# A change to a kernel

A Trainium2 kernel in raw Bass. Each change is traced through the code before it is run; then its result is given, and at the end why.

## The inputs

From the reference program:

~~~python
D_MODEL = 1024
BATCH = 1
SEQ = 512
DEPTH = 1
HEAD_DIM = 64
A_HEADS = 8
A_KV = 2
A_GROUP = A_HEADS // A_KV
A_WINDOW = 128
B_HEADS = 8
B_KV = 2
B_GROUP = B_HEADS // B_KV
CMP_LEN = 32
CMP_STRIDE = 16
CMP_HIDDEN = 256
SLC_LEN = 64
SLC_TOPK = 16
B_WINDOW = 512
Q_BLOCK = 128
REL_BUCKETS = 32
REL_MAX_EXACT = 16
REL_MAX_DIST = 128
PEER_HEADS = 8
PEER_KEYS = 128
PEER_EXPERTS = PEER_KEYS * PEER_KEYS
PEER_QDIM = 256
PEER_HALF = PEER_QDIM // 2
PEER_TOPK = 16
PEER_CHUNK = 128
PLE_DIM = 256
EPS = 1e-6
A_QW = A_HEADS * HEAD_DIM
A_KVW = A_KV * HEAD_DIM
B_QW = B_HEADS * HEAD_DIM
B_KVW = B_KV * HEAD_DIM
IN_SPLIT_SIZES = (A_QW, A_KVW, A_KVW, B_QW, B_KVW, B_KVW, B_KVW, B_KVW, B_KVW, B_KVW, 3 * B_HEADS, 2 * D_MODEL)
IN_COLS = sum(IN_SPLIT_SIZES)
kernel_name = "hybrid_swa_nsa_peer_block"
_drawn_inputs = setup_inputs
def setup_inputs(seed: int = 0) -> dict:
    key = jax.random.key(seed)
    ks = jax.random.split(key, 32)
    f32 = jnp.float32
    def nrm(k, shape, scale):
        return jax.random.normal(k, shape, f32) * scale
    L, D = DEPTH, D_MODEL
    return {
        'x': nrm(ks[0], (BATCH, SEQ, D), 1.0),
        'p': nrm(ks[1], (DEPTH, BATCH, SEQ, PLE_DIM), 1.0),
        'g_mix': 1.0 + nrm(ks[2], (L, D), 0.05),
        'w_in': nrm(ks[3], (L, D, IN_COLS), D ** -0.5),
        'a_sink': nrm(ks[4], (L, A_KV, A_GROUP), 0.5),
        'rel_bias': nrm(ks[5], (REL_BUCKETS, A_HEADS + B_HEADS), 0.5),
        'cmp_pos': nrm(ks[6], (L, CMP_LEN, HEAD_DIM), 0.1),
        'cmp_k_w1': nrm(ks[7], (L, CMP_LEN * HEAD_DIM, CMP_HIDDEN), (CMP_LEN * HEAD_DIM) ** -0.5),
        'cmp_k_w2': nrm(ks[8], (L, CMP_HIDDEN, HEAD_DIM), CMP_HIDDEN ** -0.5),
        'cmp_v_w1': nrm(ks[9], (L, CMP_LEN * HEAD_DIM, CMP_HIDDEN), (CMP_LEN * HEAD_DIM) ** -0.5),
        'cmp_v_w2': nrm(ks[10], (L, CMP_HIDDEN, HEAD_DIM), CMP_HIDDEN ** -0.5),
        'w_up_a': nrm(ks[11], (L, A_QW, D), A_QW ** -0.5),
        'w_up_b': nrm(ks[12], (L, B_QW, D), B_QW ** -0.5),
        'w_o': nrm(ks[13], (L, D, D), D ** -0.5),
        'g_ffn': 1.0 + nrm(ks[14], (L, D), 0.05),
        'peer_wq': nrm(ks[15], (L, D, PEER_HEADS * PEER_QDIM), D ** -0.5),
        'peer_k1': nrm(ks[16], (L, PEER_KEYS, PEER_HALF), PEER_HALF ** -0.5),
        'peer_k2': nrm(ks[17], (L, PEER_KEYS, PEER_HALF), PEER_HALF ** -0.5),
        'peer_u': nrm(ks[18], (L, PEER_EXPERTS, D), D ** -0.5),
        'peer_v': nrm(ks[19], (L, PEER_EXPERTS, D), 0.5),
        'g_ple': 1.0 + nrm(ks[20], (L, D), 0.05),
        'w_ple_gate': nrm(ks[21], (L, D, D), D ** -0.5),
        'w_ple': nrm(ks[22], (L, PLE_DIM, D), PLE_DIM ** -0.5),
        'g_final': 1.0 + nrm(ks[23], (D,), 0.05),
    }
def setup_inputs(seed=0):
    import zlib
    import numpy as np
    out = dict(_drawn_inputs(seed))
    spreads = {}
    factors = {'a_sink': 6.374, 'g_ple': 6.548}
    for name, (base, spread) in spreads.items():
        noise = np.random.default_rng([zlib.crc32(name.encode()), seed]).standard_normal(out[name].shape)
        drawn = base * np.exp(spread * noise) if base else spread * noise
        out[name] = __import__('jax').numpy.asarray(drawn.astype(out[name].dtype))
    for name, factor in factors.items():
        out[name] = (out[name] * factor).astype(out[name].dtype)
    return out
~~~

## The kernel

This version passes the check below. Parts that the changes do not touch are left out, as marked.

~~~python
import math
from contextlib import ExitStack
import numpy as np
import concourse.bass as bass
from concourse import mybir
D = 1024
S = 512
P = 128
TILES = S // P
KC = D // P
HALF = 512
DH = 64
HEADS = 8
GROUPS = 2
REP = HEADS // GROUPS
BUCKETS, MAX_EXACT, MAX_DIST = 32, 16, 128
CMP_LEN, CMP_STRIDE, CMP_HID = 32, 16, 256
NCMP = S // CMP_STRIDE - CMP_LEN // CMP_STRIDE + 1
LPAIR = CMP_LEN // 2
PK = 128
PH = 8
TK = 16
COLS = PH * TK
# ... lines 24 to 37 left out
NAT_COLS = 3 * 128 + 24
# ... lines 39 to 50 left out
RING = 5
SLOTS = 8
NG = 2
DT = (TILES - NG) * P
CHUNKS = PK
# ... lines 56 to 63 stand in the diff
    out = np.zeros((BUCKETS + 1, width), np.float32)
    for y in range(width):
        dist = y - (P - 1)
        if dist < 0:
            out[BUCKETS, y] = 1.0
# ... lines 69 to 75 left out
def build(nc, a, out):
    f32, i32, u32 = mybir.dt.float32, mybir.dt.int32, mybir.dt.uint32
    ALU, ACT, AX = mybir.AluOpType, mybir.ActivationFunctionType, mybir.AxisListType
    V, T, A, G = nc.vector, nc.tensor, nc.scalar, nc.gpsimd
    ctx = ExitStack()
    with ctx:
        def sb(name, shape, dt=f32):
            return ctx.enter_context(nc.sbuf_tensor(name, shape, dt))
        def sem(name):
            return ctx.enter_context(nc.semaphore(name))
        ident = sb("ident", [P, P])
        iota = sb("iota", [P, P])
        small = sb("small", [P, 8 + 8 + CMP_LEN + 8 + 256 + 256])
# ... lines 89 to 93 left out
        eidx = sb("eidx", [P, NG * COLS], i32)
        gate = sb("gate", [P, NG * COLS])
        stat = sb("stat", [P, 64])
        dots = sb("dots", [P, NG, COLS])
        wts = sb("wts", [P, NG, COLS])
        relb = sb("relb", [BUCKETS + 1, 2 * HEADS])
        epsc = sb("epsc", [P, 1])
        candno = sb("candno", [P, NCAND])
        ARENA = 50176
        ar = sb("arena", [P, ARENA])
        def place(start, shape, dt=None):
            n = int(np.prod(shape))
            assert start + n <= ARENA, (start, shape)
            v = ar[:, start:start + n]
            if dt is not None:
                v = v.bitcast(dt)
            if len(shape) == 2:
                v = v.rearrange("p (a b) -> p a b", a=shape[0])
            if len(shape) == 3:
                v = v.rearrange("p (a b c) -> p a b c", a=shape[0], b=shape[1])
            return v, start + n
        XS, ODD, SRG = 40960, 45056, 46080
        H2 = 32768
        SL = H2 + 2 * D
        xs, _ = place(XS, [TILES, D])
        ring, _ = place(ODD, [RING, D])
        odd, _ = place(ODD, [D])
        stream, end = place(SRG, [SRING, D])
        assert end == ARENA
        early, _ = place(SL, [TILES, D])
        slots = [place(SL + i * D, [D])[0] for i in range(SLOTS - 2)] + [xs[:, t, :] for t in range(NG, TILES)]
        assert SL + (SLOTS - 2) * D <= XS
        vslots = slots[:SLOTS - 2] + [place(H2 + i * D, [D])[0] for i in range(2)]
        def row_slot(n):
            return (slots if n < NG * COLS else vslots)[n % SLOTS]
        at = 0
        hT, at = place(at, [KC, S])
        oT, at = place(at, [2, REP, S])
        qk, at = place(at, [11, S])
        vn, at = place(at, [TILES, NAT_COLS])
        gsig, at = place(at, [TILES, 24])
        biasB, at = place(at, [HEADS, S])
        biasA, at = place(at, [HEADS, 2 * P])
        rbias, _ = place(at, [S + P])
        sw, at = place(at, [3, REP, S])
        pts, at = place(at, [4, S])
        gT, at = place(at, [2, 2, GROUPS * NCMP])
        kcT, at = place(at, [NCMP])
        vcs, at = place(at, [GROUPS, DH])
        cmask, at = place(at, [TILES, NCMP])
        mx, at = place(at, [32, REP])
        nm, at = place(at, [32, REP])
        den, at = place(at, [32, REP])
        rcp, at = place(at, [32, REP])
        scl, at = place(at, [32, REP])
        esk, at = place(at, [32, REP])
        cm, cme = place(at, [2, LPAIR, GROUPS * NCMP])
        gz, at = place(at, [2, KC, 2 * HT])
        assert cme <= SL and at <= XS
        mixed, _ = place(0, [CHUNKS, DT])
# ... lines 154 to 157 left out
        scr_0, _ = place(12288, [D])
        gffn, _ = place(13312, [D])
        mT, _ = place(64 * DT, [KC, S])
        s12 = [s12_0, s12_1]
        ra = 64 * DT
        for t in range(2, TILES):
            v, ra = place(ra, [2 * PH, PK])
            s12.append(v)
        assert ra == 64 * DT + KC * S
        hn = [None] * TILES
        for t in (2, 3, 0):
            hn[t], ra = place(ra, [D])
        scr = hn[0]
# ... lines 171 to 178 left out
        assert ra <= 112 * DT
        hn[1], _ = place(120 * DT, [D])
        h2T1, h2e = place(H2, [KC, HT])
        assert h2e == SL
        tops, ra = place(120 * DT - 1808, [PH, TK])
# ... lines 184 to 186 left out
        gdif, ra = place(ra, [TILES, COLS])
        gsum, ra = place(ra, [PH])
        grec, ra = place(ra, [PH])
        first, ra = place(ra, [2, COLS])
# ... lines 191 to 201 stand in the diff
        gfin, ta = place(ta, [D])
        tT, ta = place(ta, [2, KC, P])
        tsig, ta = place(ta, [2, D])
        tjunk, ta = place(ta, [D])
        assert ta <= 68 * DT
        hot, _ = place(0, [S + P])
# ... lines 208 to 216 stand in the diff
        mask_row_set = sem("mask_row_set")
        block_loaded = [sem(f"block_loaded{i}") for i in range(RING)]
        wo_block_used = sem("wo_block_used")
        pool_consts_set = sem("pool_consts_set")
# ... lines 221 to 261 left out
        experts_known = sem("experts_known")
        row_gathered = [sem(f"row_gathered{b}") for b in range(SLOTS)]
        row_used = sem("row_used")
        rows_stashed = sem("rows_stashed")
        rows_back = sem("rows_back")
        stream_loaded = [sem(f"stream_loaded{i}") for i in range(SRING)]
        split_ready = sem("split_ready")
        dense_gates_ready = sem("dense_gates_ready")
        picks_turned = sem("picks_turned")
        picks_out = sem("picks_out")
        dense_scores = sem("dense_scores")
        dense_gelu = sem("dense_gelu")
        hot1_ready = sem("hot1_ready")
        hot2_ready = sem("hot2_ready")
# ... lines 276 to 281 stand in the diff
        weights_ready = sem("weights_ready")
        dot_rows_ready = sem("dot_rows_ready")
        sum_out = sem("sum_out")
        tail_rms = sem("tail_rms")
# ... lines 286 to 296 left out
        BATCH = [(n, rh, br) for n in range(TILES) for rh in range(PAIR) for br in range(4)]
# ... lines 298 to 309 left out
        def stream_used(i):
            return (dense_scores, i + 1) if i < CHUNKS else (values_made, i - CHUNKS + 1)
        def used_up(b):
# ... lines 313 to 316 left out
            if b < B_MG:
                return proj_ready, ZT + TILES
# ... lines 319 to 331 left out
        def packed(b):
            if b < B_UP1:
                return b
            if b < B_WQ0:
                return B_UP0 + b - B_UP1
            if b < B_WO1:
                return B_UP1 + b - B_WQ0
# ... lines 339 to 348 stand in the diff
        def _(sp):
            for t in range(TILES):
                sp.dma_start(xs[:, t, :], a["x"][t * P:(t + 1) * P, :]).then_inc(x_loaded[t], 16)
            sp.dma_start(small[:, :], a["small"]).then_inc(consts_loaded, 16)
            sp.dma_start(relb[0:BUCKETS, :], a["rel_bias"]).then_inc(rel_loaded, 16)
            sp.dma_start(hot[:, :], a["hot"]).then_inc(rel_loaded, 16)
            for b in range(NBLK):
                if b >= RING:
                    sp.wait_ge(*used_up(b - RING))
                sp.dma_start(ring[:, b % RING, :], a["wpack"][packed(b), :, :]).then_inc(block_loaded[b % RING], 16)
                if b == 0:
                    sp.wait_ge(bias_rows_out, 1)
                    sp.dma_start(rdram, rbias[0:2 * HEADS, :]).then_inc(bias_rows_stored, 16)
                    sp.wait_ge(bias_rows_stored, 16)
                    for h in range(2 * HEADS):
                        w = 2 * P if h < HEADS else S
                        dst = biasA[:, h, :] if h < HEADS else biasB[:, h - HEADS, :]
                        src = bass.AP(tensor=rdram.tensor, offset=h * (S + P), ap=[[1, P], [1, w]])
                        sp.dma_start(dst, src).then_inc(bias_tiles_loaded, 16)
                if b == B_UP0:
                    sp.wait_ge(heads_out, PAIR * TILES)
# ... lines 370 to 377 stand in the diff
                else:
# ... lines 379 to 384 stand in the diff
                    sp.dma_start(wpg[:, piece, :], a["w_pg"][:, piece, :]).then_inc(consts_loaded, 16)
                if off == 0 and KC <= piece < KC + 2:
                    sp.wait_ge(values_made, 4 * piece + 4)
                    sp.dma_start(wple[:, piece - KC, :], a["w_ple"][:, piece - KC, :]).then_inc(consts_loaded, 16)
                if i == CHUNKS + TAIL_W + 40:
                    sp.wait_ge(values_made, 44)
                    sp.dma_start(pT, a["pT"]).then_inc(consts_loaded, 16)
                if i == CHUNKS + TAIL_W + 44:
                    sp.wait_ge(values_made, 48)
# ... lines 394 to 400 stand in the diff
            sp.wait_ge(out_stored, 16 * TILES)
        @block.gpsimd
        def _(pool):
            G.memset(epsc[:, :], EPS).then_inc(pool_consts_set, 1)
            G.iota(iota[:, :], pattern=[[1, P]], base=0, channel_multiplier=0,
                   allow_small_or_imprecise_dtypes=True).then_inc(pool_consts_set, 1)
            G.memset(ident[:, :], 0.0).then_inc(pool_consts_set, 1)
            G.memset(cmask, 0.0).then_inc(pool_consts_set, 1)
            pool.wait_ge(pool_consts_set, 4)
            G.affine_select(out=ident[:, :], in_=ident[:, :], compare_op=ALU.not_equal, fill=1.0, base=0,
                            pattern=[[-1, P]], channel_multiplier=1).then_inc(pool_consts_set, 1)
            G.affine_select(out=cmask, in_=cmask, compare_op=ALU.is_ge, fill=NEG, base=-(CMP_LEN - 1),
                            pattern=[[P, TILES], [-CMP_STRIDE, NCMP]], channel_multiplier=1).then_inc(pool_consts_set, 1)
            for i, (n, rh, br) in enumerate(BATCH):
                w = NCMP if br == CMP else P * len(key_tiles(n, br))
                pool.wait_ge(scale_ready, i + 1)
                for r in range(REP):
                    last = G.tensor_scalar(sw[:, i % 3, r, 0:w], sw[:, i % 3, r, 0:w],
                                           scl[:, i, r:r + 1], None, ALU.mult)
                last.then_inc(probs_ready, 1)
            def gather(n):
                values, k = divmod(n, NG * COLS)
                col = k // COLS * COLS + PICK_ORDER[k % COLS]
                if n == 0:
                    pool.wait_ge(merged, 2 * KC)
                    pool.wait_ge(experts_known, 1)
                if n == 4 * 8:
                    pool.wait_ge(experts_known, 3)
# ... lines 429 to 450 stand in the diff
            nac = [0]
            def after(ins):
                nac[0] += 1
                ins.then_inc(act_step, 1)
                act.wait_ge(act_step, nac[0])
            act.wait_ge(pool_consts_set, 1)
            def norm_rows(t, col, sq):
                after(A.activation(sq[t], xs[:, t, :], ACT.Square, accum_out=stat[:, col + t:col + t + 1]))
            for t in range(TILES):
                act.wait_ge(x_loaded[t], 16)
                norm_rows(t, 0, [early[:, i, :] for i in range(TILES)])
            A.activation(stat[:, 4:8], stat[:, 0:4], ACT.Sqrt, scale=1.0 / D, bias=epsc[:, :]).then_inc(rms_ready, 1)
            act.wait_ge(consts_loaded, 16)
            for k in range(KC):
                act.wait_ge(rows_turned, k + 1)
                A.activation(hT[:, k, :], ps[k][:, :], ACT.Copy, scale=gmix[:, k:k + 1]).then_inc(hT_ready, 1)
            for j in range(11):
                act.wait_ge(proj_ready, j + 1)
                q = j < 4 or 5 <= j < 9
                A.activation(qk[:, j, :], ps[j % 8], ACT.Copy, scale=SCALE if q else 1.0).then_inc(proj_out, 1)
            for j in range(4):
                act.wait_ge(cmp_hidden_ready, j + 1)
                A.activation(gT[:, j // 2, j % 2, :], ps[1 + j][:, 0:GROUPS * NCMP], ACT.Gelu_apprx_tanh).then_inc(cmp_gelu_ready, 1)
            for t in range(TILES):
                act.wait_ge(proj_ready, ZT + t + 1)
                A.activation(vn[:, t, :], ps[(ZT + t) % 8][:, 0:NAT_COLS], ACT.Copy).then_inc(proj_out, 1)
            act.wait_ge(proj_out, 11 + TILES)
            for t in range(TILES):
                last = A.activation(gsig[:, t, :], vn[:, t, 384:408], ACT.Sigmoid)
            last.then_inc(proj_out, 1)
            def pt_evac(i):
                n, rh, br = BATCH[i]
                rowsn = NCMP if br == CMP else P
                for q in range(PAIRS[i], PAIRS[i + 1]):
                    if q % 2 == 0:
# ... lines 486 to 488 left out
                        A.activation(pts[0:rowsn, q % 4, :], ps[5 + q % 2][0:rowsn, :], ACT.Copy).then_inc(turned_out_act, 1)
            for i in range(len(BATCH) + 2):
                if i >= 2:
                    pt_evac(i - 2)
                if i < len(BATCH):
# ... lines 494 to 496 left out
                    if br == SWA:
                        A.activation(esk[:, i, :], esk[:, i, :], ACT.Exp)
                    for r in range(REP):
                        last = A.activation(sw[:, i % 3, r, 0:w], sw[:, i % 3, r, 0:w], ACT.Exp,
                                            bias=nm[:, i, r:r + 1], accum_out=den[:, i, r:r + 1])
                    last.then_inc(exp_ready, 1)
                    if i % 2:
                        m, j = divmod(i // 2, 2)
                        act.wait_ge(gate_made, i // 2 + 1)
                        A.activation(gz[:, :, m, j * HT:(j + 1) * HT], ps[4].rearrange("p (h n) -> p h n", h=2),
                                     ACT.Copy).then_inc(gate_out, 1)
            act.wait_ge(gate_out, 2 * KC)
            for h in range(2):
                for m in range(0, KC, 2):
                    A.activation(gz[:, h, m:m + 2, :], gz[:, h, m:m + 2, :], ACT.Sigmoid).then_inc(gate_sig, 1)
            def peer_norm(t0, t1):
                for t in range(t0, t1):
                    act.wait_ge(wo_added, 2 * t + 2)
                    norm_rows(t, 8, hn)
                A.activation(stat[:, 12 + t0:12 + t1], stat[:, 8 + t0:8 + t1], ACT.Sqrt, scale=1.0 / D,
                             bias=epsc[:, :]).then_inc(rms_ready, 1)
            def turned_evac(h2T, h):
                for b in range(4):
                    act.wait_ge(rows_turned, KC + 4 * h + b + 1)
                    A.activation(h2T[:, 2 * b:2 * b + 2, :], ps[4 * h + b].rearrange("p (a b) -> p a b", a=2),
                                 ACT.Copy).then_inc(hT_ready, 1)
            def query_evac(h, p):
                act.wait_ge(query_ready, PH * h + p + 1)
                A.activation(qT[:, 2 * p:2 * p + 2, :], ps[4 + p % 2].rearrange("p (a b) -> p a b", a=2),
                             ACT.Copy).then_inc(query_out, 1)
            def score_evac(h, p):
                act.wait_ge(keyscores_ready, PH * h + p + 1)
                for t in range(2):
                    A.activation(s12[2 * h + t][:, 2 * p:2 * p + 2, :],
                                 ps[6 + p % 2][:, t * 2 * PK:(t + 1) * 2 * PK].rearrange("p (a b) -> p a b", a=2),
                                 ACT.Copy).then_inc(keyscores_out, 1)
# ... lines 533 to 538 left out
            def gate_exp(t):
                act.wait_ge(gate_args_ready, t + 1)
                A.activation(gdif[:, t, :], gdif[:, t, :], ACT.Exp).then_inc(gate_exps_ready, 1)
            def tail_norm(o):
                t = ORDER[o]
                act.wait_ge(sum_out, o + 1)
                A.activation(tjunk, xs[:, t, :], ACT.Square, accum_out=stat[:, 16 + t:17 + t]).then_inc(tail_rms, 1)
                act.wait_ge(tail_rms, 2 * o + 1)
                A.activation(stat[:, 32 + t:33 + t], stat[:, 16 + t:17 + t], ACT.Sqrt, scale=1.0 / D, bias=epsc[:, :]).then_inc(tail_rms, 1)
            def tail_gate(o):
                t = ORDER[o]
                act.wait_ge(tail_rrms, o + 1)
                for c in range(2):
                    act.wait_ge(tail_gate_made, 2 * o + c + 1)
                    A.activation(tsig[:, o % 2, c * HALF:(c + 1) * HALF], ps[TURN_BANK[o] + c], ACT.Sigmoid,
                                 scale=stat[:, 36 + t:37 + t]).then_inc(tail_gate_ready, 1)
            def tail_last_norm(o):
                t = ORDER[o]
                act.wait_ge(tail_added, o + 1)
                A.activation(tjunk, xs[:, t, :], ACT.Square, accum_out=stat[:, 20 + t:21 + t]).then_inc(final_rms, 1)
                act.wait_ge(final_rms, 2 * o + 1)
                A.activation(stat[:, 40 + t:41 + t], stat[:, 20 + t:21 + t], ACT.Sqrt, scale=1.0 / D, bias=epsc[:, :]).then_inc(final_rms, 1)
# ... lines 561 to 563 left out
            peer_norm(2, 4)
            turned_evac(h2T1, 1)
            heads_evac(1)
            gate_exp(0)
            gate_exp(1)
# ... lines 569 to 600 stand in the diff
            tail_norm(1)
            tail_gate(0)
            tail_norm(2)
            tail_last_norm(0)
# ... lines 605 to 612 left out
        def _(dve):
# ... lines 614 to 632 left out
            for t in range(TILES):
                V.tensor_scalar(early[:, t, :], xs[:, t, :], stat[:, 24 + t:25 + t], None, ALU.mult).then_inc(rows_normed, 1)
# ... lines 635 to 654 left out
            def scores(i):
# ... lines 656 to 658 left out
                if br == CMP:
                    dve.wait_ge(scores_ready, 4 * i + 4)
                    src = psum[:, 0:2, 0:2 * NCMP].rearrange("p g (r c) -> p g r c", r=2)
# ... lines 662 to 666 left out
                    V.tensor_scalar(nm[:, i, :], mx[:, i, :], NEG / 10, -1.0, ALU.max, ALU.mult).then_inc(max_ready, 1)
# ... lines 668 to 684 left out
            def row_scales(i):
# ... lines 686 to 695 left out
                V.tensor_tensor(by_group(scl[:, i, :]), by_group(rcp[:, i, :]),
                                heads_of(gsig[:, n, k * HEADS:(k + 1) * HEADS], rh), ALU.mult).then_inc(scale_ready, 1)
# ... lines 698 to 714 left out
            dve.wait_ge(proj_out, 11 + TILES + 1)
# ... lines 716 to 738 left out
            def peer_norm(t0, t1):
                dve.wait_ge(rms_ready, 2 + (t0 > 0))
                after(V.reciprocal(stat[:, 28 + t0:28 + t1], stat[:, 12 + t0:12 + t1]))
                for t in range(t0, t1):
                    V.scalar_tensor_tensor(hn[t], xs[:, t, :], stat[:, 28 + t:29 + t], gffn,
                                           ALU.mult, ALU.mult).then_inc(rows_normed, 1)
# ... lines 745 to 804 left out
            def number_experts(t, h0, h1, k0, n):
# ... lines 806 to 810 left out
                after(V.tensor_tensor(eq, eq, cidx[:, h0:h1, 0:n].unsqueeze(2).broadcast_to(shape), ALU.mult))
                after(V.tensor_reduce(esel[:, h0:h1, k0:k0 + 8], eq, AX.X, ALU.add))
            def number_low(t, half):
                number_experts(t, 4 * half, 4 * half + 4, 0, NLOW)
            def number_high(t, pair):
                number_experts(t, 2 * pair, 2 * pair + 2, 8, NCAND)
            def publish(t, h0, h1, k0, k1):
                V.tensor_copy(eidx[:, t * COLS:(t + 1) * COLS].rearrange("p (h k) -> p h k", h=PH)[:, h0:h1, k0:k1],
                              esel[:, h0:h1, k0:k1]).then_inc(experts_known, 1)
            def split(t):
                e = esel.rearrange("p h k -> p (h k)")
                i1, i2 = first[:, t - NG, :], second[:, t - NG, :]
                after(V.tensor_scalar(i1, e, 1.0 / PK, -(PK - 1) / (2 * PK), ALU.mult, ALU.add))
                after(V.tensor_scalar(i1, i1, 12582912.0, -12582912.0, ALU.add, ALU.add))
                V.scalar_tensor_tensor(i2, i1, -float(PK), e, ALU.mult, ALU.add).then_inc(split_ready, 1)
                dve.wait_ge(split_ready, t - NG + 1)
            def gates(t):
                gd = gdif[:, t, :].rearrange("p (h k) -> p h k", h=PH)
                to = gate[:, t * COLS:(t + 1) * COLS] if t < NG else gateD[:, t - NG, :]
# ... lines 830 to 832 left out
                last = V.tensor_tensor(to.rearrange("p (h k) -> p h k", h=PH), gd,
                                       grec.unsqueeze(2).broadcast_to([P, PH, TK]), ALU.mult)
                if t < NG:
# ... lines 836 to 842 left out
            def tail_turned(o):
                for c in range(2):
                    dve.wait_ge(tail_turned_pe, 2 * o + c + 1)
                    V.tensor_tensor(tT[:, o % 2, 4 * c:4 * c + 4, :], ps[TURN_BANK[o] + c].rearrange("p (a b) -> p a b", a=4),
                                    gple[:, 4 * c:4 * c + 4].unsqueeze(2).broadcast_to([P, 4, P]), ALU.mult).then_inc(tail_lhs_ready, 1)
            def tail_add(o):
                t = ORDER[o]
                dve.wait_ge(tail_embed_made, o + 1)
                for c in range(2):
                    dve.wait_ge(tail_gate_ready, 2 * o + c + 1)
                    last = V.tensor_tensor(tsig[:, o % 2, c * HALF:(c + 1) * HALF], tsig[:, o % 2, c * HALF:(c + 1) * HALF],
                                           ps[EMBED[o] + c], ALU.mult)
                after(last)
                V.tensor_tensor(xs[:, t, :], xs[:, t, :], tsig[:, o % 2, :], ALU.add).then_inc(tail_added, 1)
            def tail_out(o):
                t = ORDER[o]
                dve.wait_ge(final_rms, 2 * o + 2)
                after(V.reciprocal(stat[:, 44 + t:45 + t], stat[:, 40 + t:41 + t]))
                V.scalar_tensor_tensor(xs[:, t, :], xs[:, t, :], stat[:, 44 + t:45 + t], gfin,
# ... lines 862 to 873 stand in the diff
            for p in range(PH):
                top_of_halves(0, p)
            pair_up(0)
            top_pairs(0)
# ... lines 878 to 885 left out
                number_high(0, pair)
            publish(0, 4, 8, 0, 8)
            publish(0, 0, 8, 8, 16)
            def dot(t, k):
# ... lines 890 to 896 stand in the diff
                dve.wait_ge(gelu_ready, t + 1)
                V.tensor_tensor(wts[:, t, :], dots[:, t, :], gate[:, t * COLS:(t + 1) * COLS],
                                ALU.mult).then_inc(weights_ready, 1)
                dve.wait_ge(weights_ready, t + 1)
            def accumulate(t, k):
                n = (NG + t) * COLS + k
                w = wts[:, t, PICK_ORDER[k]:PICK_ORDER[k] + 1]
                row = row_slot(n)
                dve.wait_ge(row_gathered[n % SLOTS], 16 * (n // SLOTS + 1))
                if k == 1:
                    V.tensor_scalar(odd, row, w, None, ALU.mult).then_inc(row_used, 1)
                    return
                to = odd if k % 2 else xs[:, t, :]
                if k:
                    dve.wait_ge(row_used, n if k == 1 else n - 1)
                V.scalar_tensor_tensor(to, row, w, to, ALU.mult, ALU.add).then_inc(row_used, 1)
            def close(t):
# ... lines 914 to 923 stand in the diff
                if step == 1:
                    top_pairs(t)
                if step == 2:
                    number_low(t, 0)
# ... lines 928 to 931 left out
                if step == 4:
                    number_high(t, 2)
                    number_high(t, 3)
                    if t < NG:
# ... lines 936 to 938 left out
            def make_hots(g):
                if g >= 2:
                    dve.wait_ge(mix_made, g - 1)
                V.tensor_tensor(hot2[:, g % 2, :, :], iota[:, :].unsqueeze(1).broadcast_to([P, WGRP, P]),
                                pickT[:, 1, WGRP * g:WGRP * (g + 1)].unsqueeze(2).broadcast_to([P, WGRP, P]),
                                ALU.is_equal).then_inc(hot2_ready, 1)
# ... lines 945 to 953 stand in the diff
                    later_top(1, step)
                if off == 2 and 5 <= step < 13:
                    top_of_halves(1, step - 5)
                if off == 2 and 13 <= step < 18:
                    later_top(2, step - 13)
                if off == 2 and 18 <= step < 23:
                    later_top(3, step - 18)
# ... lines 961 to 987 stand in the diff
            close(0)
            weigh(1)
            dve.wait_ge(sum_out, 1)
            for k in range(COLS):
# ... lines 992 to 1023 left out
        def _(pe):
# ... lines 1025 to 1031 left out
            T.matmul(ps[6][0:2 * HEADS, :], relb[:, :], hot[:, 0:HALF], start=True, stop=True)
            T.matmul(ps[7][0:2 * HEADS, 0:P], relb[:, :], hot[:, HALF:S + P], start=True, stop=True).then_inc(bias_rows_ready, 1)
            pe.wait_ge(bias_rows_out, 1)
            pe.wait_ge(rows_normed, TILES)
            for k in range(KC):
                for t in range(TILES):
                    last = T.transpose(ps[k][:, t * P:(t + 1) * P], early[:, t, k * P:(k + 1) * P], ident[:, :])
                last.then_inc(rows_turned, 1)
            pe.wait_ge(hT_ready, KC)
            for j in range(ZT):
# ... lines 1042 to 1044 left out
                for k in range(KC):
                    last = T.matmul(ps[j % 8], blk(j)[:, k * P:(k + 1) * P], hT[:, k, :],
# ... lines 1047 to 1077 left out
            def queries_keys(i):
# ... lines 1079 to 1081 left out
                for rr in range(2):
# ... lines 1083 to 1086 left out
                    for g in range(GROUPS):
                        half = slice(g * DH, (g + 1) * DH)
# ... lines 1089 to 1092 left out
                        else:
                            k = qk[half, {SWA: 4, SLC: 9, WIN: 10}[br], kts[0] * P:kts[0] * P + w]
                            T.matmul(ps[2 * rr + g][:, 0:w], q, k, start=True, stop=True).then_inc(scores_ready, 1)
# ... lines 1096 to 1138 left out
            pe.wait_ge(proj_out, 11 + TILES)
# ... lines 1140 to 1181 left out
            def turn(h):
                pe.wait_ge(rows_normed, TILES + 2 * h + 2)
# ... lines 1184 to 1190 left out
            def scores(h, p):
# ... lines 1192 to 1194 left out
                for t in range(2):
                    for jj in range(2):
                        last = T.matmul(ps[6 + p % 2][:, (2 * t + jj) * PK:(2 * t + jj + 1) * PK],
                                        qT[:, 2 * p + jj, t * P:(t + 1) * P], pkeys[:, jj, :], start=True, stop=True)
                last.then_inc(keyscores_ready, 1)
            def queries(h, h2T):
# ... lines 1201 to 1203 left out
                for p in range(PH):
                    if PH * h + p >= 2:
                        pe.wait_ge(query_out, PH * h + p - 1)
                    for jj in range(2):
                        b = (B_WQ1 if h else B_WQ0) + 2 * p + jj
                        arrive(b)
                        for k in range(KC):
                            last = T.matmul(ps[4 + p % 2][:, jj * HT:(jj + 1) * HT], blk(b)[:, k * P:(k + 1) * P],
# ... lines 1212 to 1216 left out
            pe.wait_ge(heads_out, PAIR * TILES)
# ... lines 1218 to 1226 left out
            queries(1, h2T1)
            pe.wait_ge(keyscores_out, 4 * PH)
            def tail_turn(o):
# ... lines 1230 to 1233 left out
                for c in range(2):
                    for k in range(4):
                        last = T.transpose(ps[TURN_BANK[o] + c][:, k * P:(k + 1) * P],
                                           xs[:, t, (4 * c + k) * P:(4 * c + k + 1) * P], ident[:, :])
                    last.then_inc(tail_turned_pe, 1)
            def tail_gate(o):
                pe.wait_ge(consts_loaded, 16 * 14)
                pe.wait_ge(tail_lhs_ready, 2 * o + 2)
                for c in range(2):
                    for k in range(KC):
                        last = T.matmul(ps[TURN_BANK[o] + c], tT[:, o % 2, k, :], wpg[:, k, c * HALF:(c + 1) * HALF],
                                        start=(k == 0), stop=(k == KC - 1))
                    last.then_inc(tail_gate_made, 1)
            def tail_embed(o):
                t = ORDER[o]
                if o == 0:
                    pe.wait_ge(row_used, NG * COLS)
# ... lines 1251 to 1254 left out
                for c in range(2):
                    for k in range(2):
                        last = T.matmul(ps[EMBED[o] + c], pT[:, k, t * P:(t + 1) * P], wple[:, k, c * HALF:(c + 1) * HALF],
                                        start=(k == 0), stop=(k == 1))
                last.then_inc(tail_embed_made, 1)
            def next_block(i):
                pe.wait_ge(stream_loaded[i % SRING], 16 * (i // SRING + 1))
                return stream[:, i % SRING, :]
            def turn_picks():
# ... lines 1264 to 1300 stand in the diff
            for c in range(CHUNKS - SRING):
                next_block(CHUNKS + c)
                values(c, 0)
                values(c, 1).then_inc(values_made, 1)
            for c in range(CHUNKS - SRING, CHUNKS):
                next_block(CHUNKS + c)
# ... lines 1307 to 1309 left out
            for c in range(CHUNKS - SRING, CHUNKS):
                values(c, 1).then_inc(values_made, 1)
            for t in range(TILES):
                tail_gate(t)
                tail_embed(t)
                if t + 1 < TILES:
                    tail_turn(t + 1)
OUT_SHAPE = (1, S, D)
def lay_out(i):
# ... lines 1319 to 1333 left out
    for w in ("cmp_k_w1", "cmp_v_w1"):
        w1 = f[w][0].reshape(LPAIR, P, CMP_HID)
        blocks += [w1[4 * b:4 * b + 4].transpose(1, 0, 2).reshape(P, D) for b in range(4)]
    blocks += [wn[:, 2 * b:2 * b + 2].reshape(P, D) for b in range(NATB)]
    for m in range(KC):
        blocks += [by_chunk(w_in, run(m_g + m * P)), by_chunk(w_in, run(m_g + D + m * P))]
    up = np.concatenate([f["w_up_a"][0], f["w_up_b"][0]])
    up = up.reshape(2, GROUPS, REP, DH, D).transpose(0, 2, 1, 3, 4).reshape(2 * HEADS * DH, D)
# ... lines 1342 to 1344 left out
    assert len(blocks) == NPACK
    pos = f["cmp_pos"][0].T
    w2 = np.stack([f["cmp_k_w2"][0].reshape(2, P, DH), f["cmp_v_w2"][0].reshape(2, P, DH)])
    small = np.concatenate([
        f["g_mix"][0].reshape(KC, P).T, f["g_ple"][0].reshape(KC, P).T, np.concatenate([pos, pos]),
        np.broadcast_to(f["a_sink"][0].reshape(1, HEADS), (P, HEADS)),
        w2.transpose(2, 0, 1, 3).reshape(P, -1),
        f["peer_k1"][0].T, f["peer_k2"][0].T], axis=1)
    rel = f["rel_bias"]
    return {
# ... lines 1355 to 1359 left out
        "g_ffn": np.broadcast_to(f["g_ffn"][0][None], (P, D)),
        "g_final": np.broadcast_to(f["g_final"][None], (P, D)),
        "pT": f["p"][0, 0].T.reshape(2, P, S).transpose(1, 0, 2),
        "w_ple": f["w_ple"][0].reshape(2, P, D).transpose(1, 0, 2),
        "w_pg": f["w_ple_gate"][0].reshape(KC, P, D).transpose(1, 0, 2),
# ... lines 1365 to 1382 left out
~~~

## The check

Each version is built for the chip and then run in the instruction-level simulator with its race detector on. The run must end, and the outputs must be finite and agree with the reference within bounds. A version can fail by a data race, a semaphore race, a deadlock, NaN or inf, wrong values, a read of memory that it has not written, or a refusal by the build. The simulator fills memory that was never written with NaN and refuses most reads of bytes that still belong to an earlier tile.

## Change 1, to the kernel above

~~~diff
--- before.py
+++ after.py
@@ -56,8 +56,10 @@
 SRING = 4
 WGRP = 4
 WG = DT // WGRP
-W_AT = 96
-W_STEP = 2
+FIRST_MIX = 62
+TURN_AT = 59
+EARLY_DOTS = 112
+STEP_DOTS = 2
 HT = 2 * P
 def bucket_onehot():
     width = S + P
@@ -191,11 +193,10 @@
         second, ra = place(ra, [2, COLS])
         gateD, ra = place(ra, [2, COLS])
         assert ra == 120 * DT
-        TURN_AT = 112
         pickT, _ = place(ODD, [3, DT])
-        hot1, ha = place(H2, [2, WGRP, P])
+        hot1, ha = place(XS, [2, WGRP, P])
         hot2, ha = place(ha, [2, WGRP, P])
-        assert ha == SL
+        assert ha == XS + NG * D
         wpg, ta = place(0, [KC, D])
         wple, ta = place(ta, [2, D])
         pT, ta = place(ta, [2, S])
@@ -208,9 +209,18 @@
         hot = hot[0:BUCKETS + 1, :]
         psum = ctx.enter_context(nc.psum_tensor("psum", [P, 8, HALF], f32))
         ps = [psum[:, i, :] for i in range(8)]
-        hp2 = psum[:, 0:2, :].rearrange("p a b -> p (a b)")
+        dot_rows = [psum[:, 2 * t:2 * t + 2, :].rearrange("p a b -> p (a b)") for t in range(NG)]
+        def chunk_scores(c):
+            half = c // 2 % 2
+            return ps[6 + c % 2][:, half * DT:(half + 1) * DT]
+        def mix_bank(g):
+            return ps[4 + g % 2]
+        def groups_before(c):
+            return min(max(c - FIRST_MIX, 0), WG)
+        def first_copied(g):
+            return FIRST_MIX + g + 1
         rdram = nc.dram_tensor("bias_rows", (2 * HEADS, S + P), f32, kind="Internal").ap()
-        xdram = nc.dram_tensor("late_rows", (TILES - NG, P, D), f32, kind="Internal").ap()
+        xdram = nc.dram_tensor("late_rows", (TILES, P, D), f32, kind="Internal").ap()
         x_loaded = [sem(f"x_loaded{t}") for t in range(TILES)]
         consts_loaded = sem("consts_loaded")
         rel_loaded = sem("rel_loaded")
@@ -276,6 +286,8 @@
         hot2_gated = sem("hot2_gated")
         mix_made = sem("mix_made")
         mix_applied = sem("mix_applied")
+        mix_copied = sem("mix_copied")
+        late_applied = sem("late_applied")
         values_made = sem("values_made")
         first_tile_made = sem("first_tile_made")
         gelu_ready = sem("gelu_ready")
@@ -339,10 +351,10 @@
             if b < B_WQ1:
                 return B_WO0 + b - B_WO1
             return B_UP1 + b - B_WQ1
-        BANK = 2
+        VALUE_BANK = (6, 4)
         TAIL_W = 44
         ORDER = (0, 2, 3, 1)
-        TURN_BANK = (6, 2, 6, 2)
+        TURN_BANK = (2, 6, 2, 6)
         EMBED = (0, 4, 0, 4)
         block = ctx.enter_context(nc.Block())
         @block.sync
@@ -370,8 +382,8 @@
                     sp.dma_start(gffn, a["g_ffn"]).then_inc(consts_loaded, 16)
                 if b == B_WQ1 + RING - 1:
                     sp.wait_ge(wo_added, 2 * TILES)
-                    for t in range(NG, TILES):
-                        sp.dma_start(xdram[t - NG, :, :], xs[:, t, :]).then_inc(rows_stashed, 16)
+                    for t in range(TILES):
+                        sp.dma_start(xdram[t, :, :], xs[:, t, :]).then_inc(rows_stashed, 16)
             for i in range(2 * CHUNKS):
                 if i < SRING:
                     sp.wait_ge(*used_up(NBLK - 1 - (NBLK - 2 - i) % RING))
@@ -379,6 +391,10 @@
                     sp.wait_ge(*stream_used(i - SRING))
                 src = a["ut"][i, :, :] if i < CHUNKS else a["vd"][i - CHUNKS, :, :]
                 sp.dma_start(stream[:, i % SRING, :], src).then_inc(stream_loaded[i % SRING], 16)
+                if i == CHUNKS + SRING - 1:
+                    sp.wait_ge(mix_made, WG)
+                    for t in range(NG):
+                        sp.dma_start(xs[:, t, :], xdram[t, :, :]).then_inc(rows_back, 16)
                 piece, off = divmod(i - CHUNKS - TAIL_W, 4)
                 if off == 0 and 0 <= piece < KC:
                     sp.wait_ge(values_made, 4 * piece + 4)
@@ -394,7 +410,7 @@
                     sp.dma_start(gfin, a["g_final"]).then_inc(consts_loaded, 16)
             sp.wait_ge(row_used, NG * COLS)
             for t in range(NG, TILES):
-                sp.dma_start(xs[:, t, :], xdram[t - NG, :, :]).then_inc(rows_back, 16)
+                sp.dma_start(xs[:, t, :], xdram[t, :, :]).then_inc(rows_back, 16)
             for o, t in enumerate(ORDER):
                 sp.wait_ge(tile_done, o + 1)
                 sp.dma_start(out[t * P:(t + 1) * P, :], xs[:, t, :]).then_inc(out_stored, 16)
@@ -429,22 +445,16 @@
                 if n == COLS:
                     pool.wait_ge(experts_known, 4)
                 if n == SLOTS - 2:
-                    pool.wait_ge(rows_stashed, 16 * (TILES - NG))
+                    pool.wait_ge(rows_stashed, 16 * TILES)
                     pool.wait_ge(rows_normed, 2 * TILES)
                 if n >= SLOTS:
                     pool.wait_ge(row_used, n - SLOTS + 1)
                 if values and k < SLOTS and n % SLOTS >= SLOTS - 2:
-                    pool.wait_ge(mix_made, WG)
+                    pool.wait_ge(dense_scores, CHUNKS)
                 G.indirect_dma_start(out=row_slot(n), out_offset=None, in_=a["v"] if values else a["u"],
                                      in_offset=bass.IndirectOffsetOnAxis(ap=eidx[:, col:col + 1], axis=0)
                                      ).then_inc(row_gathered[n % SLOTS], 16)
-            before = COLS + W_AT + SLOTS
-            for n in range(before):
-                gather(n)
-            for g in range(WG):
-                if g % W_STEP == W_STEP - 1 and g // W_STEP >= 1:
-                    gather(before + g // W_STEP - 1)
-            for n in range(before + WG // W_STEP - 1, 2 * NG * COLS):
+            for n in range(2 * NG * COLS):
                 gather(n)
         @block.scalar
         def _(act):
@@ -569,32 +579,47 @@
             def gelu_dots(t):
                 act.wait_ge(row_used, COLS * (t + 1))
                 A.activation(dots[:, t, :], dots[:, t, :], ACT.Gelu_apprx_tanh).then_inc(gelu_ready, 1)
-            for c in range(CHUNKS):
-                if c == 8:
-                    act.wait_ge(experts_known, 3)
-                if c == 64:
-                    act.wait_ge(split_ready, 2)
-                if c == 120:
-                    act.wait_ge(dot_rows_ready, 2)
+            def dense_activate(c):
+                late = WGRP * groups_before(c)
+                sc = chunk_scores(c)
                 act.wait_ge(dense_scores, c + 1)
-                A.activation(mixed[:, c, :], ps[6 + c % 2][:, 0:DT], ACT.Gelu_apprx_tanh).then_inc(dense_gelu, 1)
-                if c == 40:
-                    gate_exp(2)
-                if c == 56:
-                    gate_exp(3)
-                if c == 104:
-                    gelu_dots(0)
-                if c == TURN_AT:
-                    act.wait_ge(picks_turned, 2)
-                    A.activation(pickT[:, 0:2, :], ps[2].rearrange("p (a b) -> p a b", a=2), ACT.Copy).then_inc(picks_out, 1)
-                    A.activation(pickT[:, 2, :], ps[3][:, 0:DT], ACT.Copy).then_inc(picks_out, 1)
-            act.wait_ge(picks_out, 2)
-            for g in range(WG):
+                if late:
+                    last = A.activation(sc[:, 0:late], sc[:, 0:late], ACT.Gelu_apprx_tanh)
+                if late < DT:
+                    last = A.activation(mixed[:, c, late:DT], sc[:, late:DT], ACT.Gelu_apprx_tanh)
+                last.then_inc(dense_gelu, 1)
+            def copy_mix(g):
+                c0 = first_copied(g)
+                act.wait_ge(mix_made, g + 1)
+                A.activation(mixed[:, c0:CHUNKS, WGRP * g:WGRP * (g + 1)],
+                             mix_bank(g).rearrange("p (j c) -> p c j", j=WGRP)[:, c0:CHUNKS, :],
+                             ACT.Copy).then_inc(mix_copied, 1)
+            def gate_hots(g):
                 act.wait_ge(hot2_ready, g + 1)
                 for j in range(WGRP):
                     last = A.activation(hot2[:, g % 2, j, :], hot2[:, g % 2, j, :], ACT.Copy,
                                         scale=pickT[:, 2, WGRP * g + j:WGRP * g + j + 1])
                 last.then_inc(hot2_gated, 1)
+            for c in range(CHUNKS):
+                if c == 8:
+                    act.wait_ge(experts_known, 3)
+                if c == TURN_AT:
+                    act.wait_ge(picks_turned, 2)
+                    A.activation(pickT[:, 0:2, :], ps[4].rearrange("p (a b) -> p a b", a=2), ACT.Copy).then_inc(picks_out, 1)
+                    A.activation(pickT[:, 2, :], ps[5][:, 0:DT], ACT.Copy).then_inc(picks_out, 1)
+                    act.wait_ge(picks_out, 2)
+                g = c - FIRST_MIX
+                if 1 <= g <= WG:
+                    copy_mix(g - 1)
+                dense_activate(c)
+                if 0 <= g + 1 < WG:
+                    gate_hots(g + 1)
+                if c == 40:
+                    gate_exp(2)
+                if c == 48:
+                    gate_exp(3)
+                if c == 104:
+                    gelu_dots(0)
             gelu_dots(1)
             act.wait_ge(values_made, 72)
             tail_norm(0)
@@ -862,12 +887,12 @@
                                        ALU.mult, ALU.mult).then_inc(tile_done, 1)
             def add_dense(t):
                 if t == NG:
-                    dve.wait_ge(rows_back, 16 * (TILES - NG))
+                    dve.wait_ge(rows_back, 16 * TILES)
                     dve.wait_ge(first_tile_made, 1)
                 else:
                     dve.wait_ge(values_made, CHUNKS)
                 for c in range(2):
-                    b = BANK + 2 * (t - NG) + c
+                    b = VALUE_BANK[t - NG] + c
                     last = V.tensor_tensor(xs[:, t, c * HALF:(c + 1) * HALF], xs[:, t, c * HALF:(c + 1) * HALF], ps[b],
                                            ALU.add)
                 last.then_inc(sum_out, 1)
@@ -890,7 +915,7 @@
                 n = t * COLS + k
                 col = PICK_ORDER[k]
                 dve.wait_ge(row_gathered[n % SLOTS], 16 * (n // SLOTS + 1))
-                V.tensor_tensor_reduce(out=row_slot(n), in0=hp2, in1=row_slot(n),
+                V.tensor_tensor_reduce(out=row_slot(n), in0=dot_rows[t], in1=row_slot(n),
                                        scale=1.0, scalar=0.0, op0=ALU.mult, op1=ALU.add,
                                        accum_out=dots[:, t, col:col + 1]).then_inc(row_used, 1)
             def weigh(t):
@@ -914,10 +939,20 @@
                 dve.wait_ge(row_used, (NG + t + 1) * COLS)
                 V.tensor_tensor(xs[:, t, :], xs[:, t, :], odd, ALU.add).then_inc(sum_out, 1)
             def apply_mix(g):
+                c0 = first_copied(g)
                 dve.wait_ge(mix_made, g + 1)
-                at = mixed[:, :, WGRP * g:WGRP * (g + 1)]
-                V.tensor_tensor(at, at, ps[4 + g % 4].rearrange("p (j c) -> p c j", j=WGRP),
+                dve.wait_ge(dense_gelu, c0)
+                at = mixed[:, 0:c0, WGRP * g:WGRP * (g + 1)]
+                V.tensor_tensor(at, at, mix_bank(g).rearrange("p (j c) -> p c j", j=WGRP)[:, 0:c0, :],
                                 ALU.mult).then_inc(mix_applied, 1)
+            def apply_late(c):
+                late = WGRP * groups_before(c)
+                if late == 0:
+                    return
+                dve.wait_ge(dense_gelu, c + 1)
+                dve.wait_ge(mix_copied, groups_before(c))
+                V.tensor_tensor(mixed[:, c, 0:late], mixed[:, c, 0:late], chunk_scores(c)[:, 0:late],
+                                ALU.mult).then_inc(late_applied, 1)
             def later_top(t, step):
                 if step == 0:
                     pair_up(t)
@@ -945,9 +980,13 @@
                 V.tensor_tensor(hot1[:, g % 2, :, :], iota[:, :].unsqueeze(1).broadcast_to([P, WGRP, P]),
                                 pickT[:, 0, WGRP * g:WGRP * (g + 1)].unsqueeze(2).broadcast_to([P, WGRP, P]),
                                 ALU.is_equal).then_inc(hot1_ready, 1)
-            V.tensor_copy(hp2, hn[0]).then_inc(dot_rows_ready, 1)
-            dve.wait_ge(dot_rows_ready, 1)
-            for k in range(COLS):
+            for t in range(NG):
+                V.tensor_copy(dot_rows[t], hn[t]).then_inc(dot_rows_ready, 1)
+            dve.wait_ge(dot_rows_ready, NG)
+            def dots_until(n0, n1):
+                for n in range(n0, n1):
+                    dot(*divmod(n, COLS))
+            for k in range(EARLY_DOTS):
                 dot(0, k)
                 step, off = divmod(k, 4)
                 if off == 2 and step < 5:
@@ -961,27 +1000,26 @@
                 if k == 40:
                     gates(0)
                     gates(1)
-                if k == 96:
+                if k == 100:
                     gates(2)
-            dve.wait_ge(row_used, COLS)
-            V.tensor_copy(hp2, hn[1]).then_inc(dot_rows_ready, 1)
-            dve.wait_ge(dot_rows_ready, 2)
-            for k in range(W_AT):
-                dot(1, k)
-                if k == 10:
                     gates(3)
             dve.wait_ge(picks_out, 2)
-            dve.wait_ge(dense_scores, CHUNKS)
-            for g in range(WG):
-                make_hots(g)
-                if g >= 2:
-                    apply_mix(g - 2)
-                if g % W_STEP == W_STEP - 1:
-                    dot(1, W_AT + g // W_STEP)
-            apply_mix(WG - 2)
-            apply_mix(WG - 1)
-            for k in range(W_AT + WG // W_STEP, COLS):
-                dot(1, k)
+            dve.wait_ge(rows_stashed, 16 * TILES)
+            make_hots(0)
+            done = EARLY_DOTS
+            for s in range(WG + 1):
+                if s + 1 < WG:
+                    make_hots(s + 1)
+                if s >= 1:
+                    apply_late(FIRST_MIX + s - 1)
+                    apply_mix(s - 1)
+                more = min(done + STEP_DOTS, NG * COLS)
+                dots_until(done, more)
+                done = more
+            for c in range(FIRST_MIX + WG, CHUNKS):
+                apply_late(c)
+            dots_until(done, NG * COLS)
+            dve.wait_ge(rows_back, 16 * NG)
             weigh(0)
             for k in range(COLS):
                 accumulate(0, k)
@@ -1264,37 +1302,45 @@
                 pe.wait_ge(split_ready, 2)
                 pe.wait_ge(dense_gates_ready, 2)
                 for t in range(2):
-                    T.transpose(ps[2][:, t * P:(t + 1) * P], first[:, t, :], ident[:, :])
+                    T.transpose(ps[4][:, t * P:(t + 1) * P], first[:, t, :], ident[:, :])
                 for t in range(2):
-                    last = T.transpose(ps[2][:, DT + t * P:DT + (t + 1) * P], second[:, t, :], ident[:, :])
+                    last = T.transpose(ps[4][:, DT + t * P:DT + (t + 1) * P], second[:, t, :], ident[:, :])
                 last.then_inc(picks_turned, 1)
                 for t in range(2):
-                    last = T.transpose(ps[3][:, t * P:(t + 1) * P], gateD[:, t, :], ident[:, :])
+                    last = T.transpose(ps[5][:, t * P:(t + 1) * P], gateD[:, t, :], ident[:, :])
                 last.then_inc(picks_turned, 1)
+            def mix(g):
+                pe.wait_ge(hot1_ready, g + 1)
+                pe.wait_ge(hot2_gated, g + 1)
+                if g < 2:
+                    pe.wait_ge(picks_out, 2)
+                else:
+                    pe.wait_ge(mix_applied, g - 1)
+                    pe.wait_ge(mix_copied, g - 1)
+                for j in range(WGRP):
+                    last = T.matmul(mix_bank(g)[:, j * P:(j + 1) * P], hot1[:, g % 2, j, :], hot2[:, g % 2, j, :],
+                                    start=True, stop=True)
+                last.then_inc(mix_made, 1)
             for c in range(CHUNKS):
                 if c == TURN_AT:
                     turn_picks()
                 u = next_block(c)
-                if c >= 2:
-                    pe.wait_ge(dense_gelu, c - 1)
+                if c >= 4:
+                    pe.wait_ge(dense_gelu, c - 3)
+                if c - 4 > FIRST_MIX:
+                    pe.wait_ge(late_applied, c - 4 - FIRST_MIX)
                 for k in range(KC):
-                    last = T.matmul(ps[6 + c % 2][:, 0:DT], u[:, k * P:(k + 1) * P], h2T1[:, k, :], start=(k == 0), stop=(k == KC - 1))
+                    last = T.matmul(chunk_scores(c), u[:, k * P:(k + 1) * P], h2T1[:, k, :], start=(k == 0), stop=(k == KC - 1))
                 last.then_inc(dense_scores, 1)
+                if 0 <= c - FIRST_MIX < WG:
+                    mix(c - FIRST_MIX)
             pe.wait_ge(dense_gelu, CHUNKS)
-            pe.wait_ge(picks_out, 2)
-            for g in range(WG):
-                pe.wait_ge(hot1_ready, g + 1)
-                pe.wait_ge(hot2_gated, g + 1)
-                if g >= 4:
-                    pe.wait_ge(mix_applied, g - 3)
-                for j in range(WGRP):
-                    last = T.matmul(ps[4 + g % 4][:, j * P:(j + 1) * P], hot1[:, g % 2, j, :], hot2[:, g % 2, j, :],
-                                    start=True, stop=True)
-                last.then_inc(mix_made, 1)
             pe.wait_ge(mix_applied, WG)
+            pe.wait_ge(mix_copied, WG)
+            pe.wait_ge(late_applied, CHUNKS - 1 - FIRST_MIX)
             def values(c, t):
                 for h in range(2):
-                    last = T.matmul(ps[BANK + 2 * t + h], mixed[:, c, t * P:(t + 1) * P],
+                    last = T.matmul(ps[VALUE_BANK[t] + h], mixed[:, c, t * P:(t + 1) * P],
                                     stream[:, c % SRING, h * HALF:(h + 1) * HALF],
                                     start=(c == 0), stop=(c == CHUNKS - 1))
                 return last
~~~

### Trace

1. Hunks in order.
 - Constants: FIRST_MIX 62, TURN_AT 59, EARLY_DOTS 112, STEP_DOTS 2; W_AT and W_STEP go.
 - hot1/hot2 move from H2 to XS, over xs tiles 0 and 1.
 - PSUM: dot_rows in banks 0-1 and 2-3; chunk_scores in halves of banks 6/7; mix_bank 4/5.
 - xdram holds four tiles; new semaphores mix_copied and late_applied.
 - VALUE_BANK (6, 4), TURN_BANK (2, 6, 2, 6).
 - SP: stashes four tiles, returns tiles 0 and 1 at i == 131, tiles 2 and 3 at the end, all on rows_back.
 - Pool: plain gather order, a new wait for the value slots.
 - ACT: dense_activate, copy_mix, gate_hots; the waits at c == 64 and c == 120 go.
 - DVE: split apply_mix, apply_late, both dot rows copied first, new rows_back wait.
 - PE: picks to banks 4/5, mixes interleaved with chunks.

2. Index limits. DT = 256, so WG = 64. groups_before(63) = 1, (126) = 64, (127) = 64. Late chunks are 63..127, which is 65, and PE waits `late_applied, CHUNKS - 1 - FIRST_MIX` = 65. copy_mix runs for g-1 = 0..63 at c = 63..126; its last slice is chunks 126:128, not empty. At c = 126, late = DT and only the PSUM activation runs, so `last` is set. hot1 plus hot2 is 2048 columns = NG*D, as asserted. These agree.

3. Does the interleaving deadlock? First trips: ACT does gate_hots(0) after chunk 61; PE runs mix(0) after chunk 62; DVE at s = 1 waits `mix_made, s` = 1 in make_hots(2), then apply_mix(0) waits dense_gelu 63. PE chunk 67 waits late_applied 1, which apply_late(63) gives at s = 2 after dense_gelu 64 and mix_copied 1. Middle, s = 30: make_hots(31) needs mix(29), made after chunk 91 and needing mix_applied 28, given at s = 28. Last: s = 64 runs apply_late(125) and apply_mix(63), needing mix(63) after chunk 125; that chunk needs late_applied 59, given at s = 60. Every wait points backwards.

4. Are mixed's columns written and multiplied in order? Group g has c0 = 63+g. apply_mix covers chunks 0..62+g after dense_gelu 63+g; chunk 62+g has late = 4g, so columns 4g..4g+3 are still in mixed. copy_mix fills the later chunks, and apply_late(c) waits for groups_before(c) copies. Closed by `dve.wait_ge(mix_copied, groups_before(c))`.

5. copy_mix(0) writes chunks 63..127 at c = 63, over the former s12, hn, first, second and gateD. Removed waits: split_ready 2 and dot_rows_ready 2. At c = 59 ACT waits picks_turned 2, which PE raises after `split_ready, 2` and `dense_gates_ready, 2`. DVE raises the gates at k = 100, behind its dot_rows wait and the last later_top at k = 90. gate_exp(3) at c = 48 needs only DVE work before that. The scratch readers are finished.

6. xs tiles 0 and 1 become hots. DVE waits `rows_stashed, 16 * TILES` = 64, the sum of all four stash DMAs, so no partial sum meets it. The return at i == 131 waits mix_made 64, so the last matmul has read the hots. vslots at H2 overlay h2T1; `pool.wait_ge(dense_scores, CHUNKS)` covers values rows 262 and 263. pickT under `odd` is last read before mix_made 64, which the rows_back data follows.

7. Tail banks. Tile 2's values use banks 6/7 after late_applied 65; tile 3's use 4/5 after mix_applied and mix_copied 64. tail_turn(0) takes 2/3, free after the dots; the guard lines of tail_turn, and those of tail_embed for o >= 1, are left out. Nothing printed breaks there.

8. Are halves of one bank accessed by two engines at once? chunk_scores(12) is bank 6 half 0 and chunk_scores(10) bank 6 half 1. PE writes chunk 12 after `dense_gelu, c - 3` = 9, so ACT may be reading chunk 10. The old wait was c-1, which excluded this. copy_mix(g) on ACT and apply_mix(g) on DVE also read one mix bank with no order between them. The Trainium skill's PSUM page says that different engines in one bank and quadrant collide even at disjoint columns, reads included. The bytes are disjoint, or both are reads, so this is a fault only where the detector judges by bank. It stays a serious candidate.

9. Can rows_back 32 be met by the wrong DMAs? SP issues at i == 131 two DMAs `xs[:, t, :], xdram[t, :, :]` with 16 each, and does not wait for them. It continues the stream, whose printed waits are stream_used, that is values_made, then `sp.wait_ge(row_used, NG * COLS)` = 256, and issues tiles 2 and 3 on the same rows_back, 16 each. DVE waits `rows_back, 16 * NG` = 32 after dots_until(done, 256).

10. row_used reaches 256 with the last dot, before the DVE wait. values_made comes from PE, whose waits are dense_gelu, mix_applied, mix_copied, late_applied and stream_loaded; none follows DVE's rows_back wait. The few SP lines left out (around the gfin load) are not shown to add such an order. So SP may issue tiles 2 and 3 before the DVE wait has passed.

11. Does queue order save it? The Trainium skill's DMA page says that completion is not FIFO per issuing engine and that two in-flight DMAs sharing a semaphore can fill each other's count. If all four were in flight together, the wait could pass while xs tile 0 or 1 is still arriving, and accumulate(0, 0) would add into it. In ordinary timing the first pair lands long before, so values would look right. The later wait for 64 is the full sum and is sound.

12. Weighing. Schedule, indices and buffer reuse hold. Two candidates remain: the same-bank overlaps at disjoint columns, met earlier in time, and the shared rows_back count. The bank overlap counts only under a bank-level check; the shared count is a fault if nothing orders the second pair after the first or after the wait. The forecast is a semaphore race on rows_back, with the bank conflict as the main alternative.

Verdict before the run: it fails with a semaphore race (chance of passing: 22 in 100).

### Result

The version failed with a data race.

~~~text
PsumBankConflict: PSUM bank conflict (core 0): Activation READ(psum) and the earlier PE WRITE(psum) both use PSUM bank 6, partitions 0-31, and nothing orders them: the earlier instruction is PE instruction #1430 and engine Activation is only synchronized with PE instructions through #1420.
Prior Instruction I-9846 :  PE Matmult out=[dt.float32@psum_set+3328:[[4096, 128], [1, 256]]] in=[dt.float32@arena_set+33024:[[50176, 128], [1, 256]], dt.float32@arena_set+48256:[[50176, 128], [1, 128]]] start_tensor_calc=False stop_tensor_calc=False tile_size=(128, 128) tile_position=(0, 0) 
Current Instruction I-3553 : ACT Activation wait:S[dense_scores]>=1 out=[dt.float32@arena_set:[[50176, 128], [1, 256]]] in=[dt.float32@psum_set+3072:[[4096, 128], [1, 256]], 0, 1, 0] func=ActivationFunctionType.Gelu_apprx_tanh  update:S[dense_gelu]++1
~~~

## Trying a fix

Step 8's fault, one pair earlier: bank 6's write at 3328 is chunk 2, the Activation read at 3072 chunk 0, with no `dense_gelu` wait before c = 4. A repair orders `late_applied`, `apply_mix` against `copy_mix` by bank too, and step 9's `rows_back` pairs.

~~~diff
--- before.py
+++ after.py
@@ -410,4 +410,5 @@
                     sp.dma_start(gfin, a["g_final"]).then_inc(consts_loaded, 16)
             sp.wait_ge(row_used, NG * COLS)
+            sp.wait_ge(rows_back, 16 * NG)
             for t in range(NG, TILES):
                 sp.dma_start(xs[:, t, :], xdram[t, :, :]).then_inc(rows_back, 16)
@@ -943,4 +944,5 @@
                 dve.wait_ge(mix_made, g + 1)
                 dve.wait_ge(dense_gelu, c0)
+                dve.wait_ge(mix_copied, g + 1)
                 at = mixed[:, 0:c0, WGRP * g:WGRP * (g + 1)]
                 V.tensor_tensor(at, at, mix_bank(g).rearrange("p (j c) -> p c j", j=WGRP)[:, 0:c0, :],
@@ -1326,8 +1328,8 @@
                     turn_picks()
                 u = next_block(c)
-                if c >= 4:
-                    pe.wait_ge(dense_gelu, c - 3)
-                if c - 4 > FIRST_MIX:
-                    pe.wait_ge(late_applied, c - 4 - FIRST_MIX)
+                if c >= 2:
+                    pe.wait_ge(dense_gelu, c - 1)
+                if c - 2 > FIRST_MIX:
+                    pe.wait_ge(late_applied, c - 2 - FIRST_MIX)
                 for k in range(KC):
                     last = T.matmul(chunk_scores(c), u[:, k * P:(k + 1) * P], h2T1[:, k, :], start=(k == 0), stop=(k == KC - 1))
~~~

Chunk c now follows the activation and late multiply of chunk c - 2 in its bank, and each `apply_mix(g)` follows `copy_mix(g)`. Chunk 65 needs `apply_late(63)`, which needs only `mix(1)` after chunk 63, so no cycle appears; chunk 127 needs `apply_late(125)`, also earlier. SP's wait orders the second `rows_back` pair after the counted one. The risk left is an unprinted guard in the tail, whose banks moved. Chance of passing: 80 in 100.

The patched version passed the check.

The pass confirms that the bank conflict is gone; the patched version was not run on a chip. The patch cures the fault but gives up PE's four-chunk lead: two chunks, as before, so the halves in `chunk_scores` buy no overlap. The `mix_copied` and `rows_back` waits had no run alone. "one pair earlier" is false: chunks 0 and 2 precede step 8's 10 and 12 by five pairs. "needs only `mix(1)`" omits `dense_gelu` 64 and `mix_copied` 1. The guard lines of `tail_turn`, and those of `tail_embed` for o >= 1, are not printed, so for them only the run speaks.

## Why change 1 failed

PSUM must be ordered by bank and quadrant for each pair of engines, reads included, however disjoint the columns. The rule comes from the Trainium skill's PSUM page. Before the change `pe.wait_ge(dense_gelu, c - 1)` kept PE out of a bank until ACT had read its previous chunk.

A chip would be harmed where the accesses coincide: colliding readers mostly get wrong data.

The trace in hindsight. Step 8 had the cause, with correct numbers for chunks 10 and 12. It went wrong in "this is a fault only where the detector judges by bank". The check's list names a data race, the result reports the bank conflict as one, and the skill page cited there makes disjoint columns no defence.

Step 12 then ranked `rows_back` first, although it called the bank overlaps "met earlier in time". The overlap arises at chunk 2, long before `rows_back` is waited on, and it is the fault that the run reported. Step 12's "The bank overlap counts only under a bank-level check" repeats the error of step 8.

Step 10 is wrong that SP lines around the `gfin` load are left out: the kernel and the diff together print all of them. The patched version has SP wait for the first `rows_back` pair before it issues the second, in the same patch as the bank repair.

Step 8's second pair, ACT and DVE reading one mix bank, is a collision by the same page's rule. The patched version orders it with `dve.wait_ge(mix_copied, g + 1)` in `apply_mix`; no run tested that pair alone.

To carry over. When a change packs two buffers into halves of one PSUM bank and loosens the producer's wait, check order by bank and quadrant for every pair of engines, reads included, however disjoint the columns. Rank a bank overlap met in the first trips above a semaphore ambiguity met much later.
